# A change to a kernel

A Trainium2 kernel in raw Bass. Each change is traced through the code before it is run; then its result is given, and at the end why.

## The inputs

From the reference program:

~~~python
D_MODEL = 2048
BATCH = 1
SEQ = 256
DEPTH = 1
HEAD_DIM = 64
D_MIX = D_MODEL
N_MIX_HEADS = D_MIX // HEAD_DIM
N_CONV_GROUPS = N_MIX_HEADS // 4
N_FOX_HEADS = (N_MIX_HEADS - N_CONV_GROUPS) // 2
N_NSA_HEADS = N_MIX_HEADS - N_CONV_GROUPS - N_FOX_HEADS
NSA_GROUP = 4
N_NSA_KV = N_NSA_HEADS // NSA_GROUP
D_FOX = N_FOX_HEADS * HEAD_DIM
D_NSA = N_NSA_HEADS * HEAD_DIM
D_NSA_KV = N_NSA_KV * HEAD_DIM
D_CONV = N_CONV_GROUPS * HEAD_DIM
IN_SPLITS = (D_FOX, D_FOX, D_FOX, N_FOX_HEADS,
             D_NSA, D_NSA_KV, D_NSA_KV, D_NSA_KV, D_NSA_KV, D_NSA_KV, D_NSA_KV, 3 * N_NSA_HEADS,
             D_CONV, D_CONV)
D_IN = sum(IN_SPLITS)
D_FF = 4 * D_MODEL
Q_BLOCK = 128
CMP_LEN = 32
CMP_STRIDE = 16
SEL_LEN = 64
N_SEL = 16
WINDOW = 512
CONV_WIDTH = 31
N_BUCKETS = 32
MAX_DISTANCE = 128
EPS = 1e-6
NEG = -1e30
BIG = 1e9
kernel_name = "hybrid_fox_nsa_conformer_adaln_trunk"
_drawn_inputs = setup_inputs
def setup_inputs(seed: int = 0) -> dict:
    key = jax.random.key(seed)
    ks = jax.random.split(key, 24)
    n = jax.random.normal
    f32 = jnp.float32
    L, Dh = CMP_LEN, HEAD_DIM
    return {
        "x": n(ks[0], (BATCH, SEQ, D_MODEL), f32),
        "c": n(ks[1], (BATCH, D_MODEL), f32),
        "w_mod": n(ks[2], (DEPTH, D_MODEL, 6 * D_MODEL), f32) * (0.5 * D_MODEL ** -0.5),
        "b_mod": n(ks[3], (DEPTH, 6 * D_MODEL), f32) * 0.02,
        "norm1_g": 1.0 + 0.05 * n(ks[4], (DEPTH, D_MODEL), f32),
        "w_in": n(ks[5], (DEPTH, D_MODEL, D_IN), f32) * D_MODEL ** -0.5,
        "b_f": jax.random.uniform(ks[6], (DEPTH, N_FOX_HEADS), f32, 3.0, 6.0),
        "w_cmp_k": n(ks[7], (DEPTH, L, Dh, Dh), f32) * (L * Dh) ** -0.5,
        "w_cmp_v": n(ks[8], (DEPTH, L, Dh, Dh), f32) * (L * Dh) ** -0.5,
        "pos_cmp": n(ks[9], (DEPTH, L, Dh), f32) * 0.5,
        "conv_w": n(ks[10], (DEPTH, CONV_WIDTH, D_CONV), f32) * CONV_WIDTH ** -0.5,
        "conv_b": n(ks[11], (DEPTH, D_CONV), f32) * 0.02,
        "conv_ln_g": 1.0 + 0.05 * n(ks[12], (DEPTH, D_CONV), f32),
        "conv_ln_b": n(ks[13], (DEPTH, D_CONV), f32) * 0.02,
        "w_out": n(ks[14], (DEPTH, D_MIX, D_MODEL), f32) * D_MIX ** -0.5,
        "norm2_g": 1.0 + 0.05 * n(ks[15], (DEPTH, D_MODEL), f32),
        "w_mlp1": n(ks[16], (DEPTH, D_MODEL, D_FF), f32) * D_MODEL ** -0.5,
        "w_mlp2": n(ks[17], (DEPTH, D_FF, D_MODEL), f32) * D_FF ** -0.5,
        "rel_bias": n(ks[18], (N_BUCKETS, N_NSA_HEADS), f32) * 0.5,
        "final_g": 1.0 + 0.05 * n(ks[19], (D_MODEL,), f32),
    }
def setup_inputs(seed=0):
    import zlib
    import numpy as np
    out = dict(_drawn_inputs(seed))
    spreads = {}
    factors = {'norm1_g': 6.885,
     'b_f': 4.004,
     'conv_b': 29.718,
     'conv_ln_g': 24.863,
     'conv_ln_b': 62.929,
     'rel_bias': 2.702,
     'norm2_g': 4.973,
     'pos_cmp': 3.029}
    for name, (base, spread) in spreads.items():
        noise = np.random.default_rng([zlib.crc32(name.encode()), seed]).standard_normal(out[name].shape)
        drawn = base * np.exp(spread * noise) if base else spread * noise
        out[name] = __import__('jax').numpy.asarray(drawn.astype(out[name].dtype))
    for name, factor in factors.items():
        out[name] = (out[name] * factor).astype(out[name].dtype)
    return out
~~~

## The kernel

This version passes the check below. Parts that the changes do not touch are left out, as marked.

~~~python
import math
from contextlib import ExitStack
import numpy as np
import concourse.bass as bass
from concourse import mybir
P = 128
D = 2048
S = 256
TT = S // P
KT = D // P
FF = 4 * D
HD = 64
NFOX = 12
NNSA = 12
# ... lines 15 to 18 left out
CMP_LEN = 32
CONV_W = 31
CT = 4
D_CONV = CT * P
GW = 512
TAIL = 176
NB = 32
NEG = -1e30
SCALE = 8.0
EPS = 1e-6
QUARTERS = 4
HALVES = 8
N_IN = 11
# ... lines 32 to 35 left out
CA, CG, FV, FE, NQ, NS, NC, FA, FB, FC, TL = range(N_IN)
STRAIGHT = (FV, FE, TL)
OPEN_LONG = {FA: 3, FB: 0, FC: 1, TL: 2}
OPEN_LATE = {CA: 3, CG: 0, FV: 1, FE: 2}
UNITS = [(g, 0, 1, g % 4, True, g not in OPEN_LONG) for g in range(N_IN)]
# ... lines 41 to 44 left out
UNITS += [(g, 3, 1, i, True, True) for g, i in ((FA, 0), (FB, 1), (FC, 0))]
UNITS += [(g, 1, 3, i, True, True) for g, i in ((NQ, 1), (NS, 0), (NC, 1))]
UNITS += [(TL, 3, 1, 0, True, True)]
N_UNITS = len(UNITS)
COPIED = [u for u, (g, q, n, _, _, closed) in enumerate(UNITS) if closed and q + n < 4]
ADDED = [u for u, (g, q, n, _, _, closed) in enumerate(UNITS) if closed and q + n == 4]
BEFORE = [max((w for w in range(u) if UNITS[w][3] == UNITS[u][3]), default=None) for u in range(N_UNITS)]
IN_QUARTERS = [(g, q) for g, first, n, *_ in UNITS for q in range(first, first + n)]
N_IN_Q = len(IN_QUARTERS)
# ... lines 54 to 59 stand in the diff
G_OUT = N_IN
G_MLP = G_OUT + 4
N_GROUPS = G_MLP + 8 * QUARTERS
# ... lines 63 to 68 left out
TAP_HALF = FIRST_HALF[ADDED[1] + 1] + 6
FOX_AT = 72
FOX_STEPS = NFOX + 1
# ... lines 72 to 110 left out
def branch_of(a):
    return (a - NFOX) // 4 % 2
def head_of(a):
    return 4 * group_of(a) + a % 4
def pairs(step):
    first, count, t = (0, NFOX, step) if step < FOX_STEPS else (NFOX, 2 * NNSA, step - FOX_STEPS)
    if t % 2:
        return None, first + t - 1, None
    return first + t if t < count else None, None, first + t - 2 if t else None
MOD_FIRST = 8
# ... lines 121 to 127 stand in the diff
LATE_MODS = (4, 5, 6, 7, 9, 11, 12, 14, 15, 17, 18, 20)
assert MOD_FIRST + sum(MODS_AT.values()) == MOD_LATE
assert MOD_LATE + len(LATE_MODS) == MOD_G2
# ... lines 131 to 141 left out
def build(nc, x_d, c_d, crow_d, wmod_d, bcol_d, bmod_d, n1_d, n2_d, fg_d, main_d, tail_d, bf_d, wck_d, wcv_d, pos_d,
          convw_d, convb_d, lng_d, lnb_d, rel_d, onehot_d, out_d):
    f32, f32r = mybir.dt.float32, mybir.dt.float32r
    ALU, ACT, AX = mybir.AluOpType, mybir.ActivationFunctionType, mybir.AxisListType
    bias_scratch = nc.dram_tensor("bias_scratch", (NNSA, BPAD), f32, kind="Internal").ap()
    ctx = ExitStack()
    with ctx:
        def sb(name, shape, dt=f32, where=ctx):
            return where.enter_context(nc.sbuf_tensor(name, shape, dt))
        def sem(name):
            return ctx.enter_context(nc.semaphore(name))
        raw = [sb(f"raw{i}", [P, 4 * GW]) for i in range(4)]
        w_hi = [sb(f"w_hi{i}", [P, 2 * GW], f32r) for i in range(4)]
        w_lo = [sb(f"w_lo{i}", [P, 2 * GW], f32r) for i in range(4)]
        mod_raw = [sb(f"mod_raw{i}", [P, D]) for i in range(2)]
# ... lines 157 to 166 left out
        b_col = sb("b_col", [P, 4 * KT])
        seen = sb("seen", [P, 1])
        c_col = sb("c_col", [P, KT])
        c_tmp = sb("c_tmp", [P, KT])
        c_act = sb("c_act", [P, KT])
        n1 = sb("n1", [P, KT])
        n2 = sb("n2", [P, KT])
        scale_h = sb("scale_h", [P, KT])
        ssq = sb("ssq", [P, 3, TT, 4])
        mean_sq = sb("mean_sq", [P, TT])
        root = sb("root", [P, TT])
        rstd = sb("rstd", [P, TT])
        newton = sb("newton", [P, TT])
        bf_b = sb("bf_b", [P, NFOX])
        convw = sb("convw", [P, CT, CONV_W])
        convb = sb("convb", [P, CT])
        table = sb("table", [P, 3])
        lng = sb("lng", [P, CT])
        lnb = sb("lnb", [P, CT])
        pos_t = sb("pos_t", [P, CMP_LEN])
        rel_t = sb("rel_t", [NB, NNSA])
# ... lines 188 to 202 left out
        K = 1024
# ... lines 204 to 213 left out
        x_a = at("x_a", 0, [P, TT, D])
        sq_a = at("sq_a", 16 * K, [P, D])
        onehot = at("onehot", 24 * K, [NB, S])
# ... lines 217 to 248 left out
        y = at("y", 48 * K, [P, TT, D])
        y_out = [raw[i] for i in range(4)]
        p_cmp_t = z_t[:, 21:24, :]
        var_b, root_b, inv_b, newton_b = (conv_in[:, i, 0:S] for i in range(4))
        quad = [ctx.enter_context(nc.psum_tensor(f"quad{i}", [P, 4 * GW], f32)) for i in range(2)]
        pair = [quad[i // 2][:, i % 2 * 2 * GW:(i % 2 + 1) * 2 * GW] for i in range(4)]
# ... lines 255 to 262 stand in the diff
        hi_done = sem("hi_done")
        lo_done = sem("lo_done")
        pe_half = sem("pe_half")
# ... lines 266 to 269 left out
        mod_step = sem("mod_step")
# ... lines 271 to 274 left out
        act_sq = sem("act_sq")
        act_root = sem("act_root")
        dve_ms = sem("dve_ms")
        rstd_ok = sem("rstd_ok")
        xn_ok = sem("xn_ok")
        xn_act = sem("xn_act")
        late_ok = sem("late_ok")
        xt_ps = sem("xt_ps")
        xt_ok = sem("xt_ok")
        col_ok = sem("col_ok")
        h_ok = sem("h_ok")
# ... lines 286 to 341 left out
        y_ok = sem("y_ok")
        y_ok_act = sem("y_ok_act")
        y_out_s = sem("y_out_s")
# ... lines 345 to 350 stand in the diff
                return [(conv_in[:, :, CONV_W - 1:], by_feature)]
            if g == CG:
                return [(conv_y[:, :, :], by_feature)]
# ... lines 354 to 359 left out
            if g == TL:
# ... lines 361 to 366 left out
        def final_part(i):
            return i // 2, slice(i % 2 * (D // 2), (i % 2 + 1) * (D // 2))
        block = ctx.enter_context(nc.Block())
        @block.sync
        def _(sp):
# ... lines 372 to 408 stand in the diff
                        modulation(m, m % 2)
                        m += 1
                if turn == X2_TURN:
                    sp.wait_ge(mt_ps, 6)
                    for tt in range(TT):
                        sp.dma_start(x2[:, tt, :], x_d[tt * P:(tt + 1) * P, :]).then_inc(x2_in, 16)
# ... lines 415 to 429 left out
            sp.wait_ge(evac_dve, 4)
            sp.dma_start(acc[1][:, :], fg_d.to_broadcast([P, D])).then_inc(fg_in, 16)
            with sp.Fori(1, QUARTERS) as q:
                mlp_loads(q)
            for i in range(4):
                tt, half = i // 2, i % 2
                sp.wait_ge(y_ok_act if i % 2 else y_ok, i // 2 + 1)
                sp.dma_start(out_d[tt * P:(tt + 1) * P, half * D // 2:(half + 1) * D // 2],
                             y_out[i][:, 0:D // 2]).then_inc(y_out_s, 16)
            sp.wait_ge(y_out_s, 4 * 16)
        @block.gpsimd
        def _(pool):
# ... lines 442 to 466 left out
            for s in range(2):
                a = acc[1 - s]
                pool.wait_ge(mod_step, (1, MOD_G2 + 1)[s])
                nc.gpsimd.memset(a[:, :], 0.0).then_inc(acc_zero, 1)
                pool.wait_ge(acc_zero, s + 1)
                pool.dma_start(a[0:1, :], bmod_d[s:s + 1, :]).then_inc(acc_init[s], 16)
# ... lines 473 to 515 stand in the diff
                    act.wait_ge(h_ready, b - 1)
                for k in (2 * b, 2 * b + 1):
                    A(h_f[b % 2][:, (k % 2) * S:(k % 2 + 1) * S], xn_t[:, k, :], ACT.Identity,
                      bias=m_sum[:, 2 * k:2 * k + 1], scale=scale_h[:, k:k + 1]).then_inc(h_ok, 1)
                act.wait_ge(h_ok, 2 * b + 2)
                A(act_hi[:, 2 * b:2 * b + 2, :], h_f[b % 2][:, :].rearrange("p (k t) -> p k t", k=2), ACT.Copy)\
                    .then_inc(h_hi, 1)
            def bias_rows():
                act.wait_ge(consts, 1)
                act.wait_ge(bias_ps, 1)
                A(bias_p[:, P - 1:P - 1 + S], aux[3][0:NNSA, 0:S], ACT.Copy, scale=SCALE).then_inc(bias_row, 1)
# ... lines 527 to 533 stand in the diff
            def conv_products(tap):
                if tap in SCALAR_TAPS:
                    i = SCALAR_TAPS.index(tap)
                    act.wait_ge(conv_sem, SCALAR_TAPS[i - 2] + 1 if i > 2 else 1)
                    for ct in range(CT):
                        dst = conv_y[:, ct, :] if tap == 0 else conv_p[i % 2][:, ct, :]
# ... lines 540 to 548 stand in the diff
                    last = A(score[a % 2][:, at:at + n], score[a % 2][:, at:at + n], ACT.Exp, scale=-1.0,
                             bias=neg_max[:, 2 * a + tt:2 * a + tt + 1],
                             accum_out=row_sum[:, 2 * a + tt:2 * a + tt + 1])
                last.then_inc(p_ready, 1)
            def copy_transposes(a):
# ... lines 554 to 556 left out
                A(prob_t[a % 2][:, :], head_bank[a % 2][:, 0:3 * P], ACT.Copy).then_inc(t_act, 1)
            def mix_hi(n):
                act.wait_ge(mt_ps, n + 1)
                dst = fox_hi[:, 2 * n:2 * n + 2, :] if n < 3 else nsa_hi[:, 2 * n - 6:2 * n - 4, :]
                A(dst, spare[:, :].rearrange("p (k t) -> p k t", k=2), ACT.Copy).then_inc(mt_hi, 1)
            def gate_piece(cg):
                act.wait_ge(pe_mod, cg + 1)
                A(acc[1][:, cg * GW:(cg + 1) * GW], spare[:, :], ACT.Copy).then_inc(gate_row, 1)
            def squares(n, cg, sums, junk):
                act.wait_ge(x2_sum, sums)
                for tt in range(TT):
                    A(junk[tt][:, cg * GW:(cg + 1) * GW], x2[:, tt, cg * GW:(cg + 1) * GW], ACT.Square,
# ... lines 569 to 580 stand in the diff
                if turn == TAP_HALF - 1:
                    act.wait_ge(evac_add, added(CG))
                    A(conv_y[:, :, :], conv_y[:, :, :], ACT.Sigmoid).then_inc(conv_sig, 1)
                if turn in H_AT:
                    scale_shift(H_AT[turn])
                if half is not None:
                    weight_hi_in(half)
                if step is not None:
                    scored, transposed, _ = pairs(step)
                    if scored is not None:
# ... lines 591 to 596 left out
                if turn in EARLY_TURNS:
                    i = 2 + EARLY_TURNS.index(turn)
                    act.wait_ge(pe_half, EARLY_END[i])
                    A(early[i - 2][:, :], pair[EARLY_PAIR[i]][:, :], ACT.Copy).then_inc(early_ok, 1)
                if turn == LF_TURN + 1:
                    act.wait_ge(evac_add, added(FE))
                    A(gate[:, :, :], val_n[:, :, COL_G:COL_G + 3 * NNSA], ACT.Sigmoid).then_inc(gate_ok, 1)
                    act.wait_ge(lf_in, 1)
                    A(lf[1][:, :, :], lf[1][:, :, :], ACT.Exp, scale=-1.0).then_inc(lf_exp, 1)
                if turn in MIX_TURNS:
                    mix_hi(MIX_TURNS.index(turn))
                if turn == NSA_TURN - PRE_ITEMS:
                    act.wait_ge(pe_half, IN_HALVES)
# ... lines 610 to 615 left out
                    A(k_swap[HD:P, :, :], z_t[0:HD, 18:21, :], ACT.Copy).then_inc(swap_ok, 1)
                    A(k_swap[0:HD, :, :], z_t[HD:P, 18:21, :], ACT.Copy).then_inc(swap_ok, 1)
                if turn == NSA_TURN:
                    act.wait_ge(ln_var, 1)
                    A(root_b, var_b, ACT.Sqrt).then_inc(ln_root, 1)
                if turn == NSA_TURN + 4:
                    act.wait_ge(ln_y, 1)
                    A(conv_in[:, :, 0:S], conv_y[:, :, :], ACT.Sigmoid).then_inc(ln_sig, 1)
                if turn == NSA_TURN + 6:
                    act.wait_ge(conv_fin, 1)
                    for b in range(2):
                        A(conv_hi[:, 2 * b:2 * b + 2, :], conv_y[:, 2 * b:2 * b + 2, :], ACT.Copy).then_inc(mc_hi, 1)
                if turn == NSA_TURN + 7:
                    act.wait_ge(cmp_x, 3)
                    A(p_cmp[:, :, :, 0:16], s_cmp[:, :, :, :], ACT.Exp, scale=1.0 / SCALE).then_inc(cmp_exp, 1)
# ... lines 631 to 639 left out
            act.wait_ge(dve_ms, 2)
            A(root[:, :], mean_sq[:, :], ACT.Sqrt).then_inc(act_root, 1)
            act.wait_ge(rstd_ok, 2)
            for n in range(2):
                cols = slice(n * (D // 2), (n + 1) * (D // 2))
                A(xn2[:, 1, cols], x2[:, 1, cols], ACT.Copy, scale=rstd[:, 1:2]).then_inc(xn_act, 1)
            act.wait_ge(col_ok, KT // 2 + 1)
            def scale_shift2(b, source):
                if b >= 2:
                    act.wait_ge(h2_ready, b - 1)
                for k in (2 * b, 2 * b + 1):
                    A(h2_f[b % 2][:, (k % 2) * S:(k % 2 + 1) * S], source[:, (k % 2) * S:(k % 2 + 1) * S],
                      ACT.Identity, bias=m_sum[:, 2 * KT + 2 * k:2 * KT + 2 * k + 1],
                      scale=scale_h[:, k:k + 1]).then_inc(h_ok, 1)
            def normalized(b):
# ... lines 655 to 657 left out
                else:
                    A(late_tile(b), aux[b % 2][:, :], ACT.Copy).then_inc(late_ok, 1)
            def first_relu(i):
                if i:
                    act.wait_ge(u_ready, i)
                A(relu[:, :], pair[UP_PAIR[i]][:, :], ACT.Relu).then_inc(up_used, 1)
            def copy_rest(q, i):
                act.wait_ge(u_ready, q * 4 + i)
                banks = quad[i % 2][:, :].rearrange("p (m h t) -> p m h t", m=4, h=2)
                A(relu[:, :].rearrange("p (k t) -> p k t", k=4), banks[:, :, 1, :], ACT.Copy).then_inc(up_copy, 1)
# ... lines 668 to 708 left out
            act.wait_ge(dve_ms, 3)
            A(root[:, :], mean_sq[:, :], ACT.Sqrt).then_inc(act_root, 1)
            act.wait_ge(rstd_ok, 3)
            act.wait_ge(y_gain, 4)
            for i in (1, 3):
                tt, cols = final_part(i)
                A(y_out[i][:, 0:D // 2], y[:, tt, cols], ACT.Copy, scale=rstd[:, tt:tt + 1]).then_inc(y_ok_act, 1)
        @block.tensor
        def _(pe):
            mm = nc.tensor.matmul
            def feature_rows(par, j, k, kk, begin, end):
                for m in range(4):
                    out = pair[par][:, m * S:(m + 1) * S]
                    cols = slice(kk * GW + m * P, kk * GW + (m + 1) * P)
# ... lines 723 to 727 left out
            def merged_rows(par, j, k, kk, begin, end):
                for m in range(4):
                    out = quad[par][:, m * GW:(m + 1) * GW]
                    cols = slice(kk * GW + m * P, kk * GW + (m + 1) * P)
# ... lines 732 to 736 left out
            def token_rows(par, j, k, kk, a_hi, a_lo, begin, end, width=GW):
                for tt in range(TT):
                    out = pair[par][:, tt * GW:tt * GW + width]
                    cols = slice(kk * width, (kk + 1) * width)
# ... lines 741 to 746 left out
            def up_group(g, par):
                for j in range(HALVES):
                    pe.wait_ge(lo_done, g * 8 + (j + 1))
# ... lines 750 to 752 left out
                    last.then_inc(pe_half, 1)
            def down_group(q, cg, gates=False):
                g = q * 8 + (G_MLP + 4 + cg)
                for j in range(HALVES):
                    if gates and j == 6:
                        pe.wait_ge(up_used, 4 * QUARTERS)
                        pe.wait_ge(mod_step, 6 * KT + 1)
                        rows(0, [aux[n][:, :] for n in range(4)])
                    pe.wait_ge(u_ready, q * 4 + (j // 2 + 1))
                    pe.wait_ge(lo_done, g * 8 + (j + 1))
# ... lines 763 to 765 left out
                    last.then_inc(pe_half, 1)
            def half_in(n):
# ... lines 768 to 775 left out
                pe.wait_ge(lo_done, n + 1)
                for kk in range(2):
# ... lines 778 to 780 left out
                    if g in STRAIGHT:
                        last = token_rows(at, n, k, kk, act_hi, act_lo, begin, end, TAIL if g == TL else GW)
                    else:
                        last = feature_rows(at, n, k, kk, begin, end)
                last.then_inc(pe_half, 1)
            def rows(a, banks):
                for cg in range(4):
# ... lines 788 to 795 stand in the diff
                    for tt in range(TT):
                        k = 2 * b + kk
# ... lines 798 to 803 stand in the diff
                if i >= 2 and j == 0:
                    pe.wait_ge(evac_add, added((NC, TL)[i - 2]))
                elif i < 2 and j == 0:
                    pe.wait_ge(early_ok, i + 1)
                elif i == 2 and j == 6:
                    pe.wait_ge(t_act, NFOX + 2 * NNSA)
                elif i == 3 and j == 6:
# ... lines 811 to 816 left out
                pe.wait_ge(lo_done, n + 1)
# ... lines 818 to 822 left out
                last.then_inc(pe_half, 1)
# ... lines 824 to 830 left out
            def scores(first):
# ... lines 832 to 835 left out
                else:
                    pe.wait_ge(t_act, first)
# ... lines 838 to 884 left out
            def mix_transposes(n):
                if n < 3:
                    pe.wait_ge(o_used, n + 1)
                    source = mix_f[:, :, 4 * n * HD:4 * (n + 1) * HD]
                else:
                    pe.wait_ge(mix_done, n - 2)
                    source = mix_n[:, :, 4 * (n - 3) * HD:4 * (n - 2) * HD]
# ... lines 892 to 912 left out
            def gate_rows(cg):
                pe.wait_ge(mod_step, MOD_H2 + 1)
                mm(spare[:, :], ones[:, :], acc[1][:, cg * GW:(cg + 1) * GW], start=True, stop=True)\
                    .then_inc(pe_mod, 1)
            for slot, (half, step) in enumerate(SLOTS):
                if step is not None:
                    scored, transposed, summed = pairs(step)
                    if summed is not None:
                        outputs(summed)
                        outputs(summed + 1)
                    if scored is not None:
                        scores(scored)
                    if transposed is not None:
# ... lines 926 to 936 stand in the diff
                if slot == MIX_SLOTS[0]:
                    pe.wait_ge(f_sb, 1)
                    mix_transposes(0)
                if slot == MIX_SLOTS[1]:
                    pe.wait_ge(mix_ready, 1)
                    mix_transposes(1)
                if slot == MIX_SLOTS[2]:
                    pe.wait_ge(mix_ready, 2)
                    mix_transposes(2)
                if slot == NSA_SLOT - 2:
# ... lines 947 to 1004 left out
                if slot == NSA_SLOT + 22:
                    pe.wait_ge(gate_row, 4)
                    compressed_outputs(2)
                if slot == MIX_SLOTS[5]:
                    pe.wait_ge(mix_mul, 6)
                    mix_transposes(5)
                if half is not None:
                    if half < IN_HALVES:
                        half_in(half)
                    else:
# ... lines 1015 to 1021 stand in the diff
                elif b >= KT // 4 + 2:
                    pe.wait_ge(late_ok, b - 1 - KT // 4)
                for kk in range(2):
# ... lines 1025 to 1029 left out
            def first_up():
                normalized(0)
                for n, (i, j) in enumerate(FIRST_UP):
# ... lines 1033 to 1039 left out
                    pe.wait_ge(lo_done, G_MLP * 8 + n + 1)
# ... lines 1041 to 1043 left out
                    last.then_inc(pe_half, 1)
# ... lines 1045 to 1066 left out
        def _(dve):
            v = nc.vector
            TS, TTn, STT = v.tensor_scalar, v.tensor_tensor, v.scalar_tensor_tensor
            chain = [0]
            def link(ins):
                ins.then_inc(dve_c, 1)
                chain[0] += 1
                dve.wait_ge(dve_c, chain[0])
            def weight_lo(g, j, width=GW):
                dve.wait_ge(hi_done, g * 8 + (j + 1))
                TTn(w_lo[j % 4][:, 0:2 * width], block_half(raw, j, width),
                    w_hi[j % 4][:, 0:2 * width].bitcast(f32), ALU.subtract).then_inc(lo_done, 1)
            def modulation_column(m, src, full, arrivals):
                dve.wait_ge(full, arrivals)
                col = m if m < MOD_G1 else m - KT
                v.tensor_tensor_reduce(out=src[:, :], in0=src[:, :], in1=acc[0][:, :], scale=1.0, scalar=0.0,
                                       op0=ALU.mult, op1=ALU.add, accum_out=m_col[:, col:col + 1])\
                    .then_inc(mod_step, 1)
            def modulation_row(m, k, gate, src, full, arrivals, first=False):
                dve.wait_ge(full, arrivals)
                if first:
                    dve.wait_ge(acc_init[gate], 16)
                dve.wait_ge(mod_step, m + 1)
                out = acc[1 - gate][:, :]
# ... lines 1091 to 1097 stand in the diff
                    modulation_column(m, *source)
            def scale_shift(first, count, done, gain, at):
                dve.wait_ge(mod_step, done + 1)
                cols = slice(2 * first, 2 * (first + count))
                link(TTn(m_sum[:, cols], m_col[:, cols], b_col[:, cols], ALU.add))
# ... lines 1103 to 1111 stand in the diff
                link(TTn(newton[:, :], newton[:, :], mean_sq[:, :], ALU.mult))
                link(TS(newton[:, :], newton[:, :], -0.5, 1.5, ALU.mult, ALU.add))
                TTn(rstd[:, :], rstd[:, :], newton[:, :], ALU.mult).then_inc(rstd_ok, 1)
            dve.wait_ge(c_sig, 1)
            TTn(c_act[:, :], c_tmp[:, :], c_col[:, :], ALU.mult)
            TTn(acc[0][:, :], acc[1][:, :], acc[0][:, :], ALU.mult).then_inc(mod_step, 1)
            dve.wait_ge(mod_step, 1)
            def split_h(b):
                dve.wait_ge(h_hi, b + 1)
                src = h_f[b % 2][:, :].rearrange("p (k t) -> p k t", k=2)
# ... lines 1122 to 1134 stand in the diff
                v.tensor_copy(act_hi[:, 2 * b:2 * b + 2, :], src).then_inc(h_hi, 1)
                dve.wait_ge(h_hi, KT // 2 + b + 1)
                TTn(act_lo[:, 2 * b:2 * b + 2, :], src, act_hi[:, 2 * b:2 * b + 2, :].bitcast(f32),
                    ALU.subtract).then_inc(h2_ready, 1)
            def add_tap(tap):
# ... lines 1140 to 1143 left out
                elif tap in VECTOR_TAPS:
                    dve.wait_ge(conv_sem, tap)
                    for ct in range(CT):
                        last = STT(conv_y[:, ct, :], conv_in[:, ct, tap:tap + S], convw[:, ct, tap:tap + 1],
                                   conv_y[:, ct, :], ALU.mult, ALU.add)
                    last.then_inc(conv_sem, 1)
                elif tap > 0:
                    n = SCALAR_TAPS.index(tap)
                    dve.wait_ge(conv_tap, n + 1)
# ... lines 1153 to 1159 stand in the diff
                last.then_inc(evac_add, 1)
            def bias_of(h, tt):
                n = (tt + 1) * P
# ... lines 1163 to 1178 left out
            def outputs(unit):
# ... lines 1180 to 1195 left out
                else:
# ... lines 1197 to 1199 left out
                    if group_of(a):
                        TTn(out, out, t, ALU.add).then_inc(mix_done, 1)
# ... lines 1202 to 1204 left out
            def compress_inputs(n):
                dve.wait_ge(evac_add, added(NC))
                dve.wait_ge(pe_half, IN_HALVES)
                dst, tokens, blocks = ((0, 0, 16), (1, 16, 15))[n]
                for odd in range(2):
                    src = z_t[odd * HD:(odd + 1) * HD, 21:24, :]
# ... lines 1211 to 1229 left out
            def mix_lo(n):
                dve.wait_ge(mt_hi, n + 1)
                hi, lo, k = (fox_hi, fox_lo, 2 * n) if n < 3 else (nsa_hi, nsa_lo, 2 * n - 6)
                TTn(lo[:, k:k + 2, :], spare[:, :].rearrange("p (k t) -> p k t", k=2),
                    hi[:, k:k + 2, :].bitcast(f32), ALU.subtract).then_inc(mix_ready, 1)
            upd3 = upd[:, :].rearrange("p (t n) -> p t n", t=TT)
            bank3 = [pair[i][:, :].rearrange("p (t n) -> p t n", t=TT) for i in range(4)]
            def out_residual(i):
                dve.wait_ge(pe_half, OUT_END[i])
# ... lines 1239 to 1241 left out
                cols = slice(i * GW, (i + 1) * GW)
                gated(bank3[OUT_PAIR[i]], acc[1], cols, i)
                dve.wait_ge(evac_dve, i + 1)
                TTn(x2[:, :, cols], x2[:, :, cols], upd3, ALU.add).then_inc(x2_sum, 1)
            def early3(i):
                return early[i - 2][:, :].rearrange("p (t n) -> p t n", t=TT)
            def early_gated(i):
                dve.wait_ge(early_ok, i - 1)
                dve.wait_ge(gate_row, 4)
                cols = slice(i * GW, (i + 1) * GW)
                link(TTn(early3(i), early3(i), view(acc[1][:, cols], [[0, TT], [1, GW]]), ALU.mult))
            def early_residual(i):
                cols = slice(i * GW, (i + 1) * GW)
                link(TTn(x2[:, :, cols], x2[:, :, cols], early3(i), ALU.add))
            def gated(bank3, row, cols, done):
                gate3 = view(row[:, cols], [[0, TT], [1, GW]])
                if done:
                    dve.wait_ge(x2_sum, done)
# ... lines 1260 to 1267 stand in the diff
                if step is not None:
                    scored, _, summed = pairs(step)
                    if scored is not None:
                        bias_scores(scored)
                        bias_scores(scored + 1)
# ... lines 1273 to 1279 stand in the diff
                if half is not None:
                    weight_lo_in(half)
                if 0 < turn - TAP_HALF - 1 < CONV_W:
                    add_tap(turn - TAP_HALF - 1)
                if turn - 1 in H_AT:
                    split_h(H_AT[turn - 1])
                if turn == LF_TURN:
                    dve.wait_ge(small_in, 16 * N_SMALL)
# ... lines 1288 to 1290 left out
                if turn == LF_TURN + 2:
# ... lines 1292 to 1302 left out
                    STT(log_f[:, :, :], s, -2.0, lf[0][:, :, :], ALU.mult, ALU.add).then_inc(lf_ok, 1)
# ... lines 1304 to 1324 left out
                if turn == NSA_TURN:
                    dve.wait_ge(ln_ps, 2)
                    TS(var_b, spare[:, S:2 * S], EPS, None, ALU.add).then_inc(ln_var, 1)
# ... lines 1328 to 1415 left out
            dve.wait_ge(rstd_ok, 2)
            for n in range(2):
                cols = slice(n * (D // 2), (n + 1) * (D // 2))
                TS(xn2[:, 0, cols], x2[:, 0, cols], rstd[:, 0:1], None, ALU.mult).then_inc(xn_ok, 1)
            def first_square(i):
# ... lines 1421 to 1427 left out
                TTn(u_lo[:, tiles, :], r3, u_hi[:, tiles, :].bitcast(f32), ALU.subtract).then_inc(u_ready, 1)
            def up_sum(q, i):
# ... lines 1430 to 1432 left out
                TTn(r3, r3, banks[:, :, 0, :], ALU.add).then_inc(up_used, 1)
                dve.wait_ge(up_used, q * 4 + (i + 1))
                STT(relu[:, :], relu[:, :], 0.0, relu[:, :], ALU.max, ALU.mult).then_inc(up_square, 1)
            def up_rest(q, i):
                tiles = slice(4 * i, 4 * i + 4)
                dve.wait_ge(u_cast, q * 4 + (i - 3))
                TTn(u_lo[:, tiles, :], relu[:, :].rearrange("p (k t) -> p k t", k=4),
                    u_hi[:, tiles, :].bitcast(f32), ALU.subtract).then_inc(u_ready, 1)
            def down_sum(q, cg, first=False):
                cols = slice(cg * GW, (cg + 1) * GW)
                dve.wait_ge(pe_half, q * 64 + 8 * (G_MLP + 4 + cg + 1))
                if first:
                    v.tensor_copy(y[:, :, cols], bank3[cg]).then_inc(evac_dve, 1)
                else:
                    dve.wait_ge(evac_dve, q * 4 + (cg + 1))
                    TTn(y[:, :, cols], y[:, :, cols], bank3[cg], ALU.add).then_inc(evac_dve, 1)
            def gate_y():
                dve.wait_ge(gate_row, 8)
                dve.wait_ge(evac_dve, 4 + 4 * (QUARTERS - 1))
                for cg in range(4):
                    cols = slice(cg * GW, (cg + 1) * GW)
                    link(TTn(y[:, :, cols], y[:, :, cols], view(acc[0][:, cols], [[0, TT], [1, GW]]), ALU.mult))
                    TTn(x2[:, :, cols], x2[:, :, cols], y[:, :, cols], ALU.add).then_inc(x2_sum, 1)
                    yield
            def down_last(cg):
                cols = slice(cg * GW, (cg + 1) * GW)
                done = 4 * QUARTERS + cg + 1
                dve.wait_ge(pe_half, 8 * (N_GROUPS - 4 + cg + 1))
                gated(bank3[cg], acc[0], cols, 8 + cg)
                dve.wait_ge(evac_dve, done)
                TTn(x2[:, :, cols], x2[:, :, cols], upd3, ALU.add).then_inc(x2_sum, 1)
# ... lines 1464 to 1466 left out
            def mlp_quarter(q, final=False):
                gating = gate_y()
                for i in range(8):
                    for j in range(HALVES):
# ... lines 1471 to 1474 left out
                        if j == 4 and i == 0:
                            down_sum(q - 1, 3, isinstance(q, int) and q == 1)
# ... lines 1477 to 1481 left out
                            next(gating)
                        weight_lo(q * 8 + (G_MLP + i), j)
                        if i < 4 and j == 3:
# ... lines 1485 to 1491 stand in the diff
                if n == 5:
                    split_h2(3)
                if n - 1 in LATE_H:
# ... lines 1495 to 1498 left out
                if n % 8 == 4 and n // 8 >= 5:
                    down_sum(0, n // 8 - 5, first=True)
# ... lines 1501 to 1516 left out
            dve.wait_ge(rstd_ok, 3)
            dve.wait_ge(y_gain, 4)
            for i in (0, 2):
                tt, cols = final_part(i)
                TS(y_out[i][:, 0:D // 2], y[:, tt, cols], rstd[:, tt:tt + 1], None, ALU.mult).then_inc(y_ok, 1)
# ... lines 1522 to 1602 left out
~~~

## The check

Each version is built for the chip and then run in the instruction-level simulator with its race detector on. The run must end, and the outputs must be finite and agree with the reference within bounds. A version can fail by a data race, a semaphore race, a deadlock, NaN or inf, wrong values, a read of memory that it has not written, or a refusal by the build. The simulator fills memory that was never written with NaN and refuses most reads of bytes that still belong to an earlier tile.

## Change 1, to the kernel above

~~~diff
--- before.py
+++ after.py
@@ -54,6 +54,10 @@
 FIRST_HALF = [2 * sum(unit[2] for unit in UNITS[:u]) for u in range(N_UNITS + 1)]
 HALF_AT = [(u, j) for u, unit in enumerate(UNITS) for j in range(2 * unit[2])]
 IN_HALVES = 2 * N_IN_Q
+HALF_AT[0:8] = [(n % 4, n // 4) for n in range(8)]
+UNIT_END = [5 + u if u < 4 else FIRST_HALF[u + 1] for u in range(N_UNITS)]
+FIRST_MODS = 4
+RAW_LOADS = (2, 2, 3, 3)
 assert N_IN_Q == 4 * N_IN
 def added(g):
     return 1 + [UNITS[u][0] for u in ADDED].index(g)
@@ -121,7 +125,7 @@
 MOD_G1 = 2 * KT
 MOD_H2 = 3 * KT
 MOD_G2 = 5 * KT
-MODS_AT = {2 * q + 1: 1 + (q in (3, 8)) for q in range(30) if q != 14}
+MODS_AT = {4: 1, 6: 1} | {2 * q + 1: 1 + (q in (3, 8)) for q in range(2, 30) if q != 14}
 MODS_AT |= {FOX_AT + AHEAD + t: 1 for t in range(1, 13)}
 MODS_AT |= {NSA_TURN + t: 1 for t in (0, 1, 2, 3, 4, 5, 6, 7, 9, 11, 12, 14, 16, 18, 20, 22, 24)}
 MOD_LATE = 68
@@ -255,8 +259,9 @@
         aux = [pair[2 + i // 2][:, i % 2 * GW:(i % 2 + 1) * GW] for i in range(4)]
         head_bank, o_bank, spare = aux[0:2], aux[2], aux[3]
         c_in = sem("c_in")
+        col_in = sem("col_in")
         small_in = sem("small_in")
-        x_in = sem("x_in")
+        x_in = [sem(f"x_in{i}") for i in range(TT)]
         consts = sem("consts")
         raw_full = [sem(f"raw_full{i}") for i in range(4)]
         mod_full = [sem(f"mod_full{i}") for i in range(2)]
@@ -345,6 +350,8 @@
         N_SMALL = 10
         def block_half(tensor, j, width):
             return tensor[(j // 2) % 4][:, (j % 2) * 2 * width:(j % 2 + 1) * 2 * width]
+        def first_half(n):
+            return raw[n % 4][:, n // 4 * 2 * GW:(n // 4 + 1) * 2 * GW]
         def results_of(g, bank):
             by_feature = bank[:, :].rearrange("p (k t) -> p k t", k=4)
             if g == CA:
@@ -372,37 +379,57 @@
             def weights(g, q):
                 sp.wait_ge(lo_done, (g - 1) * 8 + 2 * q + 2)
                 sp.dma_start(raw[q][:, :], main_d[g * 4 + q, :, :]).then_inc(raw_full[q], 16)
-            def weights_in(n):
-                sp.wait_ge(mod_step, MOD_FIRST - 4 + n + 2)
-                sp.dma_start(raw[n][:, :], main_d[n, :, :]).then_inc(raw_full[n], 16)
+            def first_part(n):
+                if n in (2, 3):
+                    sp.wait_ge(mod_step, n + 2)
+                sp.dma_start(first_half(n), main_d[n % 4, :, n // 4 * 2 * GW:(n // 4 + 1) * 2 * GW])\
+                    .then_inc(raw_full[n % 4], 16)
             def modulation(m, slot):
-                if not (isinstance(m, int) and m < MOD_FIRST + 2):
-                    sp.wait_ge(mod_step, m)
+                sp.wait_ge(mod_step, m - 2 if isinstance(m, int) and m < 6 else m)
                 sp.dma_start(mod_raw[slot][:, :], wmod_d[m, :, :]).then_inc(mod_full[slot], 16)
+            sp.dma_start(c_col[:, :], c_d).then_inc(c_in, 16)
             sp.dma_start(acc[0][:, :], crow_d.to_broadcast([P, D])).then_inc(c_in, 16)
-            sp.dma_start(c_col[:, :], c_d).then_inc(c_in, 16)
-            sp.dma_start(n1[:, :], n1_d).then_inc(c_in, 16)
-            sp.dma_start(b_col[:, :], bcol_d).then_inc(c_in, 16)
+            for m in range(2):
+                sp.dma_start(mod_raw[m][:, :], wmod_d[m, :, :]).then_inc(mod_full[m], 16)
             for tt in range(TT):
-                sp.dma_start(x_a[:, tt, :], x_d[tt * P:(tt + 1) * P, :]).then_inc(x_in, 16)
-            for m in range(MOD_FIRST):
-                if m >= 4:
-                    sp.wait_ge(mod_step, m - 4 + 2)
-                sp.dma_start(raw[m % 4][:, :], wmod_d[m, :, :]).then_inc(raw_full[m % 4], 16)
+                sp.dma_start(x_a[:, tt, :], x_d[tt * P:(tt + 1) * P, :]).then_inc(x_in[tt], 16)
+            sp.dma_start(n1[:, :], n1_d).then_inc(col_in, 16)
+            sp.dma_start(b_col[:, :], bcol_d).then_inc(col_in, 16)
+            for m in range(2, 4):
+                sp.dma_start(raw[m][:, :], wmod_d[m, :, :]).then_inc(raw_full[m], 16)
+            first_part(0)
+            first_part(1)
+            loads = [(n2[:, :], n2_d),
+                     (rel_t[:, :], rel_d), (onehot[:, :], onehot_d),
+                     (bf_b[:, :], bf_d.to_broadcast([P, NFOX])), (convw[:, :, :], convw_d),
+                     (convb[:, :], convb_d), (lng[:, :], lng_d), (lnb[:, :], lnb_d),
+                     (pos_t[0:HD, :], pos_d), (pos_t[HD:P, :], pos_d)]
+            assert len(loads) == N_SMALL
+            for dst, src in loads:
+                sp.dma_start(dst, src).then_inc(small_in, 16)
+            modulation(4, 0)
+            first_part(2)
+            modulation(5, 1)
+            first_part(3)
+            modulation(6, 0)
+            first_part(4)
+            modulation(7, 1)
+            for n in range(5, 8):
+                first_part(n)
+            for n in range(2):
+                modulation(MOD_FIRST + n, n)
             def next_quarter(r):
-                sp.wait_ge(lo_done, 2 * (r - 4) + 2)
+                sp.wait_ge(lo_done, r + 1 if r < 8 else 2 * (r - 4) + 2)
                 g, q = IN_QUARTERS[r] if r < N_IN_Q else (None, None)
                 if g == TL:
                     sp.dma_start(raw[r % 4][:, 0:4 * TAIL], tail_d[q, :, :]).then_inc(raw_full[r % 4], 16)
                 else:
                     sp.dma_start(raw[r % 4][:, :], main_d[r, :, :]).then_inc(raw_full[r % 4], 16)
-            for n in range(4):
-                weights_in(n)
-                if n < 2:
-                    modulation(MOD_FIRST + n, n)
             m = MOD_FIRST + 2
             for turn, (half, _) in enumerate(TURNS):
-                if half is not None and half % 2:
+                if half is not None and 4 <= half < 8:
+                    next_quarter(half)
+                elif half is not None and half >= 8 and half % 2:
                     next_quarter(half // 2 + 4)
                 for _ in range(MODS_AT.get(turn, 0)):
                     if m < MOD_G2:
@@ -473,43 +500,42 @@
         @block.scalar
         def _(act):
             A = nc.scalar.activation
-            act.wait_ge(c_in, 4 * 16)
+            act.wait_ge(c_in, 2 * 16)
             A(c_tmp[:, :], c_col[:, :], ACT.Sigmoid)
             A(acc[1][:, :], acc[0][:, :], ACT.Sigmoid).then_inc(c_sig, 1)
-            loads = [(n2[:, :], n2_d),
-                     (rel_t[:, :], rel_d), (onehot[:, :], onehot_d),
-                     (bf_b[:, :], bf_d.to_broadcast([P, NFOX])), (convw[:, :, :], convw_d),
-                     (convb[:, :], convb_d), (lng[:, :], lng_d), (lnb[:, :], lnb_d),
-                     (pos_t[0:HD, :], pos_d), (pos_t[HD:P, :], pos_d)]
-            for dst, src in loads:
-                act.dma_start(dst, src).then_inc(small_in, 16)
-            assert len(loads) == N_SMALL
             def sqrt_table(n):
                 act.wait_ge(c_sig, 1)
                 A(table[:, n:n + 1], c_tmp[:, 0:1], ACT.Sqrt)
             sqrt_table(0)
-            act.wait_ge(x_in, 16 * TT)
-            for n in range(4 * TT):
-                tt, cg = n % TT, n // TT
-                A(sq_a[:, n * GW // 2:(n + 1) * GW // 2].bitcast(mybir.dt.bfloat16),
-                  x_a[:, tt, cg * GW:(cg + 1) * GW], ACT.Square, accum_out=ssq[:, 0, tt, cg:cg + 1])\
-                    .then_inc(act_sq, 1)
+            for tt in range(TT):
+                act.wait_ge(x_in[tt], 16)
+                A(sq_a[:, tt * (D // 2):(tt + 1) * (D // 2)].bitcast(mybir.dt.bfloat16), x_a[:, tt, :], ACT.Square,
+                  accum_out=ssq[:, 0, tt, 0:1]).then_inc(act_sq, 1)
             act.wait_ge(dve_ms, 1)
             A(root[:, :], mean_sq[:, :], ACT.Sqrt).then_inc(act_root, 1)
-            act.wait_ge(rstd_ok, 1)
-            for tt in range(TT):
-                A(x_a[:, tt, :], x_a[:, tt, :], ACT.Copy, scale=rstd[:, tt:tt + 1]).then_inc(xn_ok, 1)
-            for b in range(KT // 2):
+            def scale_x(half):
+                act.wait_ge(rstd_ok, 1)
+                cols = slice(half * (D // 2), (half + 1) * (D // 2))
+                for tt in range(TT):
+                    A(x_a[:, tt, cols], x_a[:, tt, cols], ACT.Copy, scale=rstd[:, tt:tt + 1]).then_inc(xn_ok, 1)
+            def copy_x(b):
                 act.wait_ge(xt_ps, b + 1)
                 A(xn_t[:, 2 * b:2 * b + 2, :], aux[b % 2][:, :].rearrange("p (k t) -> p k t", k=2),
                   ACT.Copy).then_inc(xt_ok, 1)
+            def first_hi(n):
+                act.wait_ge(raw_full[n], 16 * (RAW_LOADS[n] - 1))
+                A(w_hi[n][:, :], first_half(n), ACT.Copy).then_inc(hi_done, 1)
             def weight_hi(g, j, width=GW):
-                act.wait_ge(raw_full[j // 2], (g + (1 + MOD_FIRST // 4)) * 16)
-                if not (isinstance(g, int) and g == 0 and j < 4):
-                    act.wait_ge(pe_half, g * 8 + j - 3)
+                act.wait_ge(raw_full[j // 2], (g + RAW_LOADS[j // 2]) * 16)
+                act.wait_ge(pe_half, g * 8 + j - 3)
                 A(w_hi[j % 4][:, 0:2 * width], block_half(raw, j, width), ACT.Copy).then_inc(hi_done, 1)
             def weight_hi_in(n):
-                weight_hi(n // 8, n % 8, TAIL if n < IN_HALVES and UNITS[HALF_AT[n][0]][0] == TL else GW)
+                if n < 8:
+                    act.wait_ge(raw_full[n % 4], 16 * RAW_LOADS[n % 4])
+                    act.wait_ge(pe_half, n - 3)
+                    A(w_hi[n % 4][:, :], first_half(n), ACT.Copy).then_inc(hi_done, 1)
+                else:
+                    weight_hi(n // 8, n % 8, TAIL if n < IN_HALVES and UNITS[HALF_AT[n][0]][0] == TL else GW)
             def scale_shift(b):
                 act.wait_ge(col_ok, b + 1)
                 if b >= 2:
@@ -527,7 +553,7 @@
                 act.wait_ge(bias_row, 1)
                 act.dma_start(bias_scratch[:, :], bias_p[:, :]).then_inc(bias_out, 16)
             def copy_result(u):
-                act.wait_ge(pe_half, FIRST_HALF[u + 1])
+                act.wait_ge(pe_half, UNIT_END[u])
                 for dst, src in results_of(UNITS[u][0], pair[UNITS[u][3]]):
                     last = A(dst, src, ACT.Copy)
                 last.then_inc(evac_act, 1)
@@ -540,9 +566,21 @@
                         last = A(dst, conv_in[:, ct, tap:tap + S], ACT.Copy if tap else ACT.Identity,
                                  scale=convw[:, ct, tap:tap + 1], bias=0.0 if tap else convb[:, ct:ct + 1])
                     last.then_inc(conv_tap, 1)
-            for b in range(2):
-                scale_shift(b)
-                weight_hi_in(b)
+            scale_x(0)
+            copy_x(0)
+            copy_x(1)
+            first_hi(0)
+            scale_shift(0)
+            first_hi(1)
+            copy_x(2)
+            copy_x(3)
+            first_hi(2)
+            scale_x(1)
+            first_hi(3)
+            for b in range(4, 8):
+                copy_x(b)
+            bias_rows()
+            scale_shift(1)
             def exp_scores(a):
                 act.wait_ge(s_biased, a + 1)
                 for tt, (at, n) in enumerate(((0, P), (P, S))):
@@ -569,12 +607,10 @@
                       accum_out=ssq[:, n, tt, cg:cg + 1]).then_inc(act_sq, 1)
             junk = [xn2[:, tt, :] for tt in range(TT)]
             for turn, (half, step) in enumerate(TURNS):
-                if turn < 2:
+                if turn < FIRST_MODS:
                     continue
-                if turn == 5:
-                    bias_rows()
                 for u in COPIED:
-                    if turn == FIRST_HALF[u + 1] + 3:
+                    if turn == UNIT_END[u] + 3:
                         if u == COPIED[0]:
                             act.wait_ge(bias_out, 16)
                         copy_result(u)
@@ -788,8 +824,8 @@
                     last = mm(banks[cg], ones[:, :], acc[a][:, cg * GW:(cg + 1) * GW], start=True, stop=True)
                 last.then_inc(pe_mod, 1)
             pe.wait_ge(consts, 1)
-            pe.wait_ge(xn_ok, TT)
-            for b in range(KT // 2):
+            def x_transposes(b):
+                pe.wait_ge(xn_ok, 2 if b < 4 else 4)
                 if b >= 2:
                     pe.wait_ge(xt_ok, b - 1)
                 for kk in range(2):
@@ -798,6 +834,8 @@
                         last = nc.tensor.transpose(aux[b % 2][:, kk * S + tt * P:kk * S + (tt + 1) * P],
                                                    x_a[:, tt, k * P:(k + 1) * P], ident[:, :])
                 last.then_inc(xt_ps, 1)
+            for b in range(4):
+                x_transposes(b)
             def half_out(n):
                 i, j = OUT_ITEMS[n - IN_HALVES]
                 at = EARLY_PAIR[i] if i >= 2 and j < 3 else OUT_PAIR[i]
@@ -926,11 +964,12 @@
                         transposes(transposed)
                         transposes(transposed + 1)
                 if slot == 2:
+                    for b in range(4, 8):
+                        x_transposes(b)
                     pe.wait_ge(small_in, 16 * N_SMALL)
                     mm(spare[0:NNSA, 0:S], rel_t[:, :], onehot[:, :], start=True, stop=True).then_inc(bias_ps, 1)
-                if slot == FIRST_HALF[2]:
                     pe.wait_ge(xt_ok, KT // 2)
-                if slot == FIRST_HALF[3]:
+                if slot == 3:
                     pe.wait_ge(bias_row, 1)
                 if slot == F_SLOT:
                     forget_sums()
@@ -1015,7 +1054,7 @@
                         half_out(half)
             def normalized(b):
                 half = 1 if b < KT // 4 else 2
-                pe.wait_ge(xn_ok, TT + half)
+                pe.wait_ge(xn_ok, 2 * TT + half)
                 pe.wait_ge(xn_act, half)
                 if 2 <= b < KT // 4 + 2:
                     pe.wait_ge(h_ok, 2 * (KT // 2 + b - 1))
@@ -1091,7 +1130,7 @@
                 STT(out, src[:, :], c_act[:, bass.ds(k, 1)], out, ALU.mult, ALU.add).then_inc(mod_step, 1)
             def later_modulation(m):
                 n = m - MOD_FIRST
-                source = (mod_raw[n % 2], mod_full[n % 2], 16 * (n // 2 + 1))
+                source = (mod_raw[n % 2], mod_full[n % 2], 16 * (n // 2 + 4))
                 if MOD_G1 <= m < MOD_H2:
                     modulation_row(m, m - MOD_G1, 0, *source, first=m == MOD_G1)
                 else:
@@ -1103,9 +1142,11 @@
                 STT(scale_h[:, at:at + count], view(m_sum[:, cols], [[2, count]], 1), 1.0, gain[:, at:at + count],
                     ALU.add, ALU.mult).then_inc(col_ok, 1)
             def inverse_rms(n):
-                dve.wait_ge(act_sq, 4 * TT * (n + 1))
-                link(v.tensor_reduce(newton[:, :], ssq[:, n, :, :], AX.X, ALU.add))
-                TS(mean_sq[:, :], newton[:, :], 1.0 / D, EPS, ALU.mult, ALU.add).then_inc(dve_ms, 1)
+                dve.wait_ge(act_sq, TT + 4 * TT * n)
+                total = ssq[:, 0, :, 0] if n == 0 else newton[:, :]
+                if n:
+                    link(v.tensor_reduce(newton[:, :], ssq[:, n, :, :], AX.X, ALU.add))
+                TS(mean_sq[:, :], total, 1.0 / D, EPS, ALU.mult, ALU.add).then_inc(dve_ms, 1)
                 dve.wait_ge(act_root, n + 1)
                 link(v.reciprocal(rstd[:, :], root[:, :]))
                 link(TTn(newton[:, :], rstd[:, :], rstd[:, :], ALU.mult))
@@ -1122,13 +1163,30 @@
                 TTn(act_lo[:, 2 * b:2 * b + 2, :], src, act_hi[:, 2 * b:2 * b + 2, :].bitcast(f32),
                     ALU.subtract).then_inc(h_ready, 1)
             def weight_lo_in(n):
-                weight_lo(n // 8, n % 8, TAIL if n < IN_HALVES and UNITS[HALF_AT[n][0]][0] == TL else GW)
-            for m in range(MOD_FIRST):
-                if m == 2:
-                    inverse_rms(0)
-                modulation_column(m, raw[m % 4], raw_full[m % 4], 16 * (m // 4 + 1))
-                if m % 4 == 3:
-                    scale_shift(m // 2 - 1, 2, m + 1, n1, m // 2 - 1)
+                if n < 8:
+                    dve.wait_ge(hi_done, n + 1)
+                    TTn(w_lo[n % 4][:, :], first_half(n), w_hi[n % 4][:, :].bitcast(f32), ALU.subtract)\
+                        .then_inc(lo_done, 1)
+                else:
+                    weight_lo(n // 8, n % 8, TAIL if n < IN_HALVES and UNITS[HALF_AT[n][0]][0] == TL else GW)
+            modulation_column(0, mod_raw[0], mod_full[0], 16)
+            modulation_column(1, mod_raw[1], mod_full[1], 16)
+            inverse_rms(0)
+            modulation_column(2, raw[2], raw_full[2], 16)
+            modulation_column(3, raw[3], raw_full[3], 16)
+            dve.wait_ge(col_in, 2 * 16)
+            scale_shift(0, 2, 4, n1, 0)
+            weight_lo_in(0)
+            split_h(0)
+            weight_lo_in(1)
+            modulation_column(4, mod_raw[0], mod_full[0], 32)
+            weight_lo_in(2)
+            modulation_column(5, mod_raw[1], mod_full[1], 32)
+            weight_lo_in(3)
+            modulation_column(6, mod_raw[0], mod_full[0], 48)
+            modulation_column(7, mod_raw[1], mod_full[1], 48)
+            scale_shift(2, 2, 8, n1, 2)
+            split_h(1)
             def split_h2(b):
                 dve.wait_ge(h_ok, KT + 2 * b + 2)
                 src = h2_f[b % 2][:, :].rearrange("p (k t) -> p k t", k=2)
@@ -1153,7 +1211,7 @@
                     dve.wait_ge(conv_sem, tap)
                     TTn(conv_y[:, :, :], conv_y[:, :, :], conv_p[n % 2][:, :, :], ALU.add).then_inc(conv_sem, 1)
             def add_result(u):
-                dve.wait_ge(pe_half, FIRST_HALF[u + 1])
+                dve.wait_ge(pe_half, UNIT_END[u])
                 dve.wait_ge(evac_act, 1 + [UNITS[c][0] for c in COPIED].index(UNITS[u][0]))
                 for dst, src in results_of(UNITS[u][0], pair[UNITS[u][3]]):
                     last = TTn(dst, dst, src, ALU.add)
@@ -1260,8 +1318,8 @@
                 TTn(upd3, bank3, gate3, ALU.mult).then_inc(evac_dve, 1)
             m = MOD_FIRST
             for turn, (half, step) in enumerate(TURNS):
-                if turn < 2:
-                    split_h(turn)
+                if turn < FIRST_MODS:
+                    continue
                 if turn == 8:
                     dve.wait_ge(bias_out, 16)
                     link(v.memset(conv_in[:, :, 0:CONV_W - 1], 0.0))
@@ -1273,7 +1331,7 @@
                     if summed is not None and summed % 4 == 2:
                         outputs(summed // 4)
                 for u in ADDED:
-                    if turn == FIRST_HALF[u + 1] + 3:
+                    if turn == UNIT_END[u] + 3:
                         add_result(u)
                 if turn == TAP_HALF:
                     add_tap(-1)
@@ -1485,7 +1543,7 @@
                             gate2_row(q, i)
             def gate2_row(q, i, first=False):
                 modulation_row(q * 4 + (5 * KT + i), q * 4 + i, 1, mod_raw[i % 2], mod_full[i % 2],
-                               q * 32 + 16 * ((5 * KT - MOD_FIRST + i) // 2 + 1), first)
+                               q * 32 + 16 * ((5 * KT - MOD_FIRST + i) // 2 + 4), first)
             for b in range(3):
                 split_h2(b)
             for n in range(4, 8 * HALVES):
~~~

### Trace

1. Hunks in order.
   - HALF_AT[0:8] is interleaved. UNIT_END, FIRST_MODS=4 and RAW_LOADS=(2,2,3,3) are new. MODS_AT starts at turns 4 and 6.
   - Semaphores: col_in is new, and x_in is split per tt.
   - first_half(n) names half of raw[n%4].
   - SP: new load order into acc[0], mod_raw, x_a, raw, the small constants and first_part(0..7); next_quarter waits change.
   - ACT: square passes of D wide, scale_x, copy_x, first_hi; bias_rows moves.
   - PE: x_transposes is split 4 + 4; the slot 2 and slot 3 waits move; normalized waits 2*TT+half.
   - DVE: mod_full counts are +4, inverse_rms changes, and there is a new straight prologue. UNIT_END replaces FIRST_HALF in the evacuations.

2. Interleaving. Halves 0..3 are (unit 0..3, j=0), and halves 4..7 are the same units with j=1. Units 0..3 are one quarter each, using pairs 0..3. Unit 0 ends after half 4, so pe_half is 5; unit 3 ends at 8. `5 + u` gives 5, 6, 7, 8. Unit 4 keeps FIRST_HALF[5]=10. These agree.

3. Pairs 2 and 3 are also aux. Does half 2 overwrite transposes that are still unread? Slot 2 runs x_transposes(4..7) and the bias product, then waits xt_ok 8 before half 2 writes pair 2. Half 3 writes pair 3, where spare lies, after `bias_row` 1, which follows ACT's read of aux[3]. Both are closed.

4. Transposes. b<4 covers columns 0..1023; scale_x(0) scales exactly these with xn_ok 1, 2. b=4..7 waits 4 from scale_x(1). scale_x(1) writes columns 1024..2047, disjoint from the earlier reads. b=2 waits xt_ok 1 and b=4 waits xt_ok 3, so each aux bank has been copied before reuse. normalized counted TT+half before; the first phase now adds 4, so 2*TT+half is right.

5. Square sums. Each tt writes D bf16 values into D/2 fp32 words, and both fit in sq_a's 8 KiB, ending at 24 KiB where onehot starts. ssq[:,0,tt,0] is the only column written, and inverse_rms(0) reads only `ssq[:, 0, :, 0]` after act_sq 2. For n=1 it waits 2+8=10, which is the new total. No unwritten column is read.

6. Deadlock question over the prologue.
   - ACT: scale_x(0), copy_x(0), copy_x(1), first_hi(0), scale_shift(0), which waits col_ok 1.
   - DVE: columns 0..3, then scale_shift gives col_ok 1, needing n1 and b_col through col_in 32, both issued by SP early.
   - DVE then waits hi_done 1, h_hi 1 and hi_done 2, all supplied by ACT.
   - ACT's copy_x(4..7) needs PE slot 2, which needs halves 0 and 1, that is lo_done 2 and the split of b=0. DVE gives these before column 4.
   - bias_rows needs small_in, issued by SP before modulation(4,0).
   - scale_shift(1) needs col_ok 2 after column 7, whose load waits mod_step 7.
   No cycle appears. The h_ready waits inside half_in are not printed.

7. mod_step values: the first product gives 1, and column m gives m+2. modulation(4,0) waits 2 (column 0 done), modulation(5,1) waits 3, modulation(6,0) waits 6 (column 4 done), modulation(7,1) waits 7 (column 5 done), and modulation(8,0) waits 8. Every mod_raw slot is consumed before refill. mod_raw[0] receives loads 0, 4, 6, 8, so load 8 reaches 64 = 16*4, as later_modulation asks.

8. raw counts. raw[0] and raw[1] get first_part twice, 32 in total. raw[2] and raw[3] get a modulation and two parts, 48. RAW_LOADS is (2,2,3,3). For r=4, weight_hi asks (1+2)*16=48 on raw[0]. next_quarter(4) waits lo_done 5, when halves 0 and 4 have both been subtracted. r=7 waits 8. Closed.

9. The intermediate waits: first_hi(n) waits 16*(RAW_LOADS[n]-1), which is 16, 16, 32, 32, while the same semaphore later gets first_part(n+4). Can part n+4 be in flight before part n is known to have landed? The Trainium skill's DMA page says a DMA's 16 increments come from engines that finish independently, that completion is not FIFO per issuing engine, and that two in-flight DMAs sharing one semaphore can meet a wait before the earlier one has landed.
   - n=0: first_part(4) follows SP's wait for mod_step 6. Column 4 is issued after DVE waited hi_done 1 in weight_lo_in(0), so part 0 had landed.
   - n=1: part 5 follows mod_step 7; weight_lo_in(1) stands before column 4. Ordered.
   - n=2: part 6 follows mod_step 7, which is column 5. weight_lo_in(2) stands before column 5, so hi_done 3 was met. Ordered.
   - n=3: part 7 follows only mod_step 7 too, since `if n in (2, 3)` gives it no wait of its own. DVE's order is `weight_lo_in(2)`, `modulation_column(5, ...)`, `weight_lo_in(3)`. The wait for hi_done 4 comes after column 5. Mod_step 8 is what would imply it, and SP asks for 8 only in modulation(8,0), after part 7 is issued.

10. Does anything else order part 3 before part 7? Part 3 is issued after mod_step 5. Column 5 depends on modulation(5,1), issued before part 3, which says nothing of part 3. Columns 4 and weight_lo_in(2) depend on raw[2] and mod_raw[0]. ACT's first_hi(3) stands after scale_x(1) and gives SP nothing before part 7. So raw_full[3] stands at 16 after modulation 3, and parts 3 and 7 can both be adding to it while first_hi(3) waits for 32. A mix of their increments can meet 32 with part of raw[3][:, 0:1024] still old modulation data. The two destinations are disjoint halves, so the fault lies in the semaphore.

11. Remaining places. x_in is one semaphore per load, so waits at 16 are sound; c_in and col_in are waited at full totals. Part 2 waits mod_step 4 and part 3 waits 5, so columns 2 and 3 have been read. MODS_AT loses two turns and gains two, keeping its sum. w_hi reuse for n>=4 waits pe_half n-3.

12. The forecast: counts, PSUM reuse and wait order close, but first_part(7) shares raw_full[3] with a first_part(3) that nothing proves complete, one mod_step short of order. A detector working from ordering would be expected to report it when first_hi(3) waits at 32. The remaining doubt is whether the simulator treats DMAs of one queue as ordered.

Verdict before the run: it fails with a semaphore race (chance of passing: 24 in 100).

### Result

The version failed with a data race.

~~~text
RaceCondition: Single-core race (core 0)
READ(xn_t_62) without proper synchronization with prior op WRITE(xn_t_62) which is Activation instruction #9, but this READ is only synchronized with Activation instructions through #8.
Prior Instruction I-949 : ACT Activation wait:S[xt_ps]>=1 out=[dt.float32@xn_t_62_set:[[4096, 128], [1, 512]]] in=[dt.float32@quad1_set:[[2048, 128], [1, 512]], 0, 1, 0] func=ActivationFunctionType.Copy  update:S[xt_ok]++1
Current Instruction I-955 : ACT Activation wait:S[col_ok]>=1 out=[dt.float32@h_f0_63_set:[[512, 128], [1, 256]]] in=[dt.float32@xn_t_62_set:[[4096, 128], [1, 256]], dt.float32@m_sum_set:[[64, 128], [1, 1]], dt.float32@scale_h_set:[[16, 128], [1, 1]], 0] func=ActivationFunctionType.Identity  update:S[h_ok]++1
~~~

## Trying a fix

The message sets scale_shift(0), which reads xn_t columns 0 and 1, against copy_x(0), Activation instruction #9; its wait for col_ok 1 covers only instructions through #8. Before, the whole loop of copies ran first, and copy 2's wait for xt_ps 3 implied xt_ok 1. The new ACT order puts `scale_shift(0)` after `copy_x(1)` and `first_hi(0)`; PE's b=1 waits for no xt_ok, so program order alone remains. A repair can supply xt_ok b+1 on ACT. In scale_shift it covers every b. Steps 9 and 10 found another fault, not reported here: first_part(7) can add to raw_full[3] while first_hi(3) waits for 32. lo_done 4 before part 7 orders it after part 3, since DVE's weight_lo_in(3) follows first_hi(3).

~~~diff
--- before.py
+++ after.py
@@ -383,4 +383,6 @@
                 if n in (2, 3):
                     sp.wait_ge(mod_step, n + 2)
+                if n == 7:
+                    sp.wait_ge(lo_done, 4)
                 sp.dma_start(first_half(n), main_d[n % 4, :, n // 4 * 2 * GW:(n // 4 + 1) * 2 * GW])\
                     .then_inc(raw_full[n % 4], 16)
@@ -539,4 +541,5 @@
             def scale_shift(b):
                 act.wait_ge(col_ok, b + 1)
+                act.wait_ge(xt_ok, b + 1)
                 if b >= 2:
                     act.wait_ge(h_ready, b - 1)
~~~

Each scale_shift(b) follows copy_x(b), so the xt_ok wait is always reachable and proves the write. Later copies increment xt_ok in order on the same engine. The wait for lo_done 4 needs parts 0 to 3 and columns up to 5, all loaded before it, so no cycle appears. Counts and space stay unchanged. The first fault stopped the check early, so a later one in the half_in waits, which are not printed, or in the evacuations may still show. Chance of passing: 72 in 100.

The patched version passed the check.

The pass confirms the added waits together; the patched version was not run on a chip. The xt_ok wait cures the race. But the first try's "its wait for col_ok 1 covers only instructions through #8" is false: `dve.wait_ge(act_root, n + 1)` carries only #6; #8 comes through `xt_ps` and `xn_ok`. The lo_done hunk is untested alone; `hi_done` 4 would suffice, since `first_hi(3)` then has passed its wait for 32 and part 7 writes the other half of `raw[3]`, so that wait orders more than this fault needs.

## Why change 1 failed

The message supplies the deciding rule: issue order on one engine does not order this read after write, so a wait or an explicit drain has to carry the copy's completion. In the passing kernel the last copy's wait for `xt_ps` 8 implied `xt_ok` 6 through PE's `pe.wait_ge(xt_ok, b - 1)`.

The chip is unclear. The Trainium skill's VectorE page reports stale same-engine reads, one of them with a ScalarE accumulator, and an intervening DVE op as a remedy. Here `copy_x(1)` and `first_hi(0)` stand between on ScalarE; no chip run shows whether they suffice.

The trace in hindsight. Step 6 went wrong. It listed "copy_x(0), copy_x(1), first_hi(0), scale_shift(0), which waits col_ok 1" but tested only for deadlock, and never asked which wait proves `copy_x(0)` complete before the read of `xn_t`. Step 12 repeats the miss in saying that "wait order" closes, and its verdict names a semaphore race where the run reported a data race. Step 4 checked `xt_ok` only for reuse of the aux banks.

The second fault of steps 9 and 10 recounts correctly: part 7 is issued after `mod_step` 7, which column 5 gives, before `weight_lo_in(3)`. Its increments are ordered neither after the wait for 32 nor after all of part 3's, since engines finish independently. No run reported it, and none tested its hunk alone. The patched version orders it by waiting for `lo_done` 4 before part 7. The doubt in step 12 about DMA order concerned this fault only.

To carry over. When a change moves a consumer earlier among its producers on the same engine, recount which completed instruction each wait proves. An ordering that came through another engine's buffer-reuse wait can vanish with the move.
